# A change to a kernel

A Trainium2 kernel in raw Bass. Each change is traced through the code before it is run; then its result is given, and at the end why.

## The inputs

From the reference program:

~~~python
D_MODEL = 1024
BATCH = 1
SEQ = 512
DEPTH = 1
D_MIX = D_MODEL
A_WIDTH = D_MIX // 4
A_GROUPS = 4
A_GROUP_DIM = A_WIDTH // A_GROUPS
A_CHUNK = 128
B_WIDTH = D_MIX // 4
B_EXPAND = 64
B_HEADS = B_WIDTH // B_EXPAND
B_KDIM = B_EXPAND
B_VDIM = B_WIDTH // B_HEADS
B_FDIM = B_HEADS * B_KDIM
B_CHUNK = 128
C_WIDTH = D_MIX - A_WIDTH - B_WIDTH
C_HEAD_DIM = 64
C_HEADS = C_WIDTH // C_HEAD_DIM
C_BLOCK = 128
COL_WIDTHS = (A_WIDTH, A_WIDTH, A_WIDTH,
              B_FDIM, B_FDIM, B_WIDTH, B_WIDTH,
              C_WIDTH, C_WIDTH, C_WIDTH, C_WIDTH, C_HEADS)
D_IN = 3 * A_WIDTH + 2 * B_FDIM + 2 * B_WIDTH + 4 * C_WIDTH + C_HEADS
NORM_EPS = 1e-6
F_FLOOR = 1e-30
DEPTH_2 = 2
GRID_W = 64
BLOCK_Q = 128
EPS = 1e-6
N_BRANCH = 4
A_HEADS = 4
A_DH = 128
A_WIDTH_2 = A_HEADS * A_DH
A_CONV = 3
B_HEADS_2 = 8
B_KV = 2
B_DH = 64
B_WIDTH_2 = B_HEADS_2 * B_DH
ROPE_THETA = 10000.0
C_HEADS_2 = 8
C_DH = 64
C_WIDTH_2 = C_HEADS_2 * C_DH
C_WIN_R = 8
C_WIN_C = 16
D_HEADS = 4
def setup_inputs(seed=0):
    out = dict(first_inputs(seed))
    for name, value in second_inputs(seed + 1).items():
        if name != "x":
            out[name + "_2"] = value
    return out
def setup_inputs(seed=0):
    import zlib
    import numpy as np
    out = dict(_drawn_inputs(seed))
    spreads = {}
    factors = {'gmlp_ln_g': 8.0,
     'gmlp_ln_b': 8.0,
     'gmlp_b_s': 2.868,
     'hgrn_onorm_g': 3.458,
     'a_norm_g_2': 6.76,
     'b_qnorm_g_2': 8.0,
     'b_knorm_g_2': 8.0,
     'c_rpb_2': 51.767,
     'd_lambda_k1_2': 3.116,
     'd_subln_g_2': 4.403,
     'norm2_g_2': 2.961,
     'final_g_2': 8.186}
    for name, (base, spread) in spreads.items():
        noise = np.random.default_rng([zlib.crc32(name.encode()), seed]).standard_normal(out[name].shape)
        drawn = base * np.exp(spread * noise) if base else spread * noise
        out[name] = jnp.asarray(drawn.astype(out[name].dtype))
    for name, factor in factors.items():
        out[name] = (out[name] * factor).astype(out[name].dtype)
    return out
~~~

## The kernel

This version passes the check below. Parts that the changes do not touch are left out, as marked.

~~~python
from contextlib import ExitStack
import numpy as np
import concourse.bass as bass
from concourse import mybir
F32 = mybir.dt.float32
F32R = mybir.dt.float32r
BF16 = mybir.dt.bfloat16
U32 = mybir.dt.uint32
ACT = mybir.ActivationFunctionType
ALU = mybir.AluOpType
AX = mybir.AxisListType.X
P = 128
SEQ = 512
NT = SEQ // P
# ... lines 15 to 18 left out
BIG = 1e30
# ... lines 20 to 22 left out
DH = 64
SCALE = DH ** -0.5
# ... lines 25 to 45 left out
GATE_ROWS = 36
SPLIT_ROWS = 64 + GATE_ROWS
GATE_BANK = 5
class Block:
    def __init__(self, name, weight, row0, kchunks, col0, cols, orient, src="h", gates=False, order=None, by_tile=False, bank0=0,
                 beside=None):
        self.name, self.weight, self.row0, self.kchunks = name, weight, row0, kchunks
        self.col0, self.cols, self.orient, self.src, self.gates = col0, cols, orient, src, gates
# ... lines 54 to 88 left out
        for half in range(2):
            out[f"G{b}{half}"] = Block(f"G{b}{half}", w, 0, KD, COL2["GL"] + 1024 * b + 512 * half, 512, "feat")
            out[f"U{b}{half}"] = Block(f"U{b}{half}", f"w_up_{'abcd'[b]}_2:{l}", 0, 4, 512 * half, 512, "feat", "y")
    for half in range(2):
        out[f"O{half}"] = Block(f"O{half}", f"w_out_2:{l}", 0, KD, 512 * half, 512, "tok", by_tile=half == 1)
# ... lines 94 to 97 left out
        for half in range(2):
            out[f"FD{f}{half}"] = Block(f"FD{f}{half}", f"w_ffn_down_2:{l}", FFN_COL0[f], n // P, 512 * half,
                                        512, "tok", "y", by_tile=half == 1 and f == len(FFN_COLS) - 1)
# ... lines 101 to 137 left out
class Count:
# ... lines 139 to 143 left out
    def at(self, name):
        return self.seen.get(name, 0)
# ... lines 146 to 154 left out
def by_column(z):
    return z.rearrange("p (r c) -> p c r", c=GRID_C)
def column_rows(z):
    return z.rearrange("p (c r) -> p c r", r=GRID_R)
def diff_items():
    return [dict(kind="diff", h=h, t=t, comp=c, kmax=SEQ, head=h, q=((4 * c + h) // 2, h % 2),
# ... lines 161 to 163 left out
    return [(it["q"], it["k"]) for it in items[::NT]]
def keeps_k(items, g):
    rows = row_groups(items)
# ... lines 167 to 172 stand in the diff
    return [y0 + sum(weighs(it) for it in items[:s]) for s in range(len(items))]
def first_slot(it):
    return NT * (it["h"] % 2) + it["t"]
# ... lines 176 to 184 left out
def scan_step(s):
    h, j, back = s // 8, s % 8 // 2, s % 2
    lo, hi = (0, (j + 1) * P) if back else (j * P, SEQ)
# ... lines 188 to 202 left out
def build(nc, a, out):
# ... lines 204 to 209 left out
    with ctx:
# ... lines 211 to 216 left out
        yH = sb("yH", [P, 4, SEQ], F32R)
        yL = sb("yL", [P, 4, SEQ], F32R)
# ... lines 219 to 224 left out
        ytok = sb("ytok", [P, NT, SEQ])
        tab = sb("tab", [P, BIAS0 + 2 * BIAS_W])
        sbufS = sb("sbufS", [P, 3, SEQ])
        sbufPT = sb("sbufPT", [P, 2, SEQ])
# ... lines 229 to 237 left out
        at = [0]
# ... lines 239 to 261 left out
        lsum = cols(8)
        lsum0 = cols(2 * NT)
        rs = cols(4)
# ... lines 265 to 309 left out
        bank = [ctx.enter_context(nc.psum_tensor(f"bank{i}", [P, SEQ], F32)) for i in range(8)]
        SC, TP, PV = 4, 6, 7
# ... lines 312 to 326 left out
        names = """
            x_tile0 x_tile1 x_tile2 x_tile3 ident_norm consts masks_ready landed0 landed1 landed2 w_hi w_lo groups free0 free1 free2 free3 free4 free5
            act_step dve_step gp_step
            one_set half_ready norm_sq norm_ms norm_sd rstd_ready gained_ready xn_ready xn2_ready tp_done tp_hi tp_free
            left_ready right_ready
            sc_done hi_done split_done k_low_done mx_done ex_done pt_done ptev pv_done y_done
            tab_dma0 tab_dma1 bias_dma0 bias_dma1 table_ready mask_dma v_out v_moved e_done qk_done p_done o_done hh_done
            sq_ready ms_ready sd_ready conv_done conv_tanh merged_ready merged_hi merged_lo qk_ready row_abs row_log rows_ready pad_zero logits_done rowt_done rowt_read mcol_ready
            tanh_ready ropeq_ready y_ready hid_hi hid_ready
# ... lines 336 to 342 stand in the diff
        free = [S[f"free{j}"] for j in range(GATE_BANK + 1)]
        block = ctx.enter_context(nc.Block())
        def wsrc(b, k0, kn):
            name, _, l = b.weight.partition(":")
# ... lines 347 to 350 left out
        def raw_view(u):
            b, k0, kn, _ = units[u]
            return wraw[:, u % RAW_SLOTS, 0:kn * b.cols].rearrange("p (k n) -> p k n", k=kn)
        landed_at, parts_seen = [], [0] * RAW_SLOTS
        for u, (b, _, _, _) in enumerate(units):
            parts_seen[u % RAW_SLOTS] += len(b.parts)
            landed_at.append(16 * parts_seen[u % RAW_SLOTS])
        def w_views(u):
            b, k0, kn, _ = units[u]
# ... lines 360 to 386 left out
        def _(sp):
# ... lines 388 to 390 left out
            def weight(u):
                b, k0, kn, _ = units[u]
# ... lines 393 to 413 left out
        def _(pool):
# ... lines 415 to 488 left out
        def _(pe):
# ... lines 490 to 518 left out
            def dense(l, name, fresh=0, between=None, start=0, stop=None, each=None, hidden=None,
                      by_chunk=None, gated=None):
                b = by_name[(l, name)]
                chunk = n.at("tp") - fresh + sum(kn for _, kn in b.units[:start])
                if b.by_tile:
                    stop = len(b.units) - 2
                for i, (_, kn) in list(enumerate(b.units))[start:stop]:
                    chunk += kn
                    if fresh and not (by_chunk and i == 0):
                        pe.wait_ge(S["tp_free"], chunk)
                    if gated is not None:
                        pe.wait_ge(S["merged_lo"], gated + chunk - n.at("tp"))
                    for t in range(b.banks):
                        group(b, i, t, by_chunk if (i, t) == (0, 0) else None, hidden)
                        if each and (i, t) in each:
                            each[i, t]()
                    if between:
                        between(i)
                if b.by_tile:
                    for i, t in PAIR_ORDER:
                        group(b, stop + i, t)
            def transposes(src, chunks, ready, count, each=0, halves=True, banks=None):
                if count:
                    pe.wait_ge(S[ready], n(ready, count))
                for k in chunks if isinstance(chunks, tuple) else range(chunks):
                    if each:
                        pe.wait_ge(S[ready], n(ready, each))
                    i = n("tp") - 1
                    n("tp_hi", int(halves))
                    if i >= TR_BANKS:
                        pe.wait_ge(S["tp_free"], i - TR_BANKS + 1)
                    dst = bank[banks[k] if banks else SC + i % TR_BANKS]
                    for t in range(NT):
                        mm = pe.transpose(dst[:, t * P:(t + 1) * P], src[:, t, k * P:(k + 1) * P],
                                          ident[:, :])
                    mm.then_inc(S["tp_done"], 1)
            def normed(l, name, last=None, late_right=False):
# ... lines 556 to 558 left out
                for sem, count in (("tp", KD), ("tp_hi", KD), ("xn_ready", NT), ("xn2_ready", NT)):
# ... lines 560 to 580 left out
                def last_right():
                    pe.wait_ge(S["xn2_ready"], right + NT)
                    for k in (4, 5, 6):
                        turn(k, NT - 1).then_inc(S["tp_done"], 1)
# ... lines 585 to 587 left out
                for k in (0, 1, 2, 3):
                    turn(k, NT - 1).then_inc(S["tp_done"], 1)
                if not late_right:
                    last_right()
                for t in range(b.banks):
                    if t:
                        pe.wait_ge(S["tp_free"], c0 + t + 2)
# ... lines 595 to 598 left out
                    if t == 1:
                        for tt in range(NT):
                            mm = turn(7, tt)
                        mm.then_inc(S["tp_done"], 1)
                dense(l, name, KD, start=1)
            def softmax(items, v, side):
                i0 = n("items", len(items)) - len(items)
                nth_y = y_numbers(items, n)
                kind = items[0]["kind"]
                biased = kind in ("nat", "diff")
                pe.wait_ge(S["tp_free"], n.at("tp"))
                pe.wait_ge(S["low_zero"], n("low_zero"))
                for s in range(max(len(items) + 3, len(side))):
                    if s < len(items):
                        it, i = items[s], i0 + s
                        if i >= 2:
                            pe.wait_ge(S["mx_done" if biased else "ex_done"], i - 1)
                        if s in (0, 1):
                            pe.wait_ge(S["ex_done"], i0)
                        kmax, dst = it["kmax"], bank[SC + i % 2]
                        tok = slice(it["t"] * P, (it["t"] + 1) * P)
# ... lines 620 to 624 left out
                        keys = slice(it.get("key0", 0), it.get("key0", 0) + kmax)
                        pe.matmul(dst[:, 0:kmax], q_split[slot][:, tok], k_twice[slot][:, keys], start=True, stop=False)
                        mm = pe.matmul(dst[:, 0:kmax], q_split[slot][:, tok], k_low[slot][:, keys], start=False,
                                       stop=kind != "fox")
                        if kind == "fox":
                            pe.matmul(dst[:, 0:kmax], row_sel[0:SPLIT_ROWS, it["h"]:it["h"] + 1].to_broadcast(
                                [SPLIT_ROWS, P]), row_nm[0:SPLIT_ROWS, 0:kmax], start=False, stop=True)
                            mm = pe.matmul(dst[:, kmax - P:kmax], ident16[:, :], causal16[:, :], start=False, stop=True,
                                           skip_group_check=True)
                        mm.then_inc(S["sc_done"], 1)
                    if s < len(side) and side[s]:
                        group(*side[s])
                    if 2 <= s < len(items) + 2 and weighs(items[s - 2]):
# ... lines 638 to 643 stand in the diff
                            pe.wait_ge(S["ptev"], y)
                        for c in range(it["kmax"] // P):
                            mm = pe.transpose(bank[TP][:, c * P:(c + 1) * P], sbufS[:, y % 3, c * P:(c + 1) * P],
                                              ident[:, :])
                        mm.then_inc(S["pt_done"], 1)
# ... lines 649 to 661 stand in the diff
                if t in (0, 3):
                    return v1[:, c + 2 * (t // 3), :]
                return v2[:, c + t - 1, :]
            def evacuated(b):
                for j in range(b.banks):
                    pe.wait_ge(free[j], b.nth[j] + 1)
            def mlstm(l, side):
                i0 = 32 * l
                for s in range(36):
                    if s < 32:
                        i, (h, j, back, lo, hi) = i0 + s, scan_step(s)
# ... lines 673 to 682 left out
                    if s in SCAN_VALUES:
                        h, t, back = SCAN_VALUES[s]
                        nth = i0 + SCAN_ORDER.index((h, t, back))
                        pe.wait_ge(S["p_done"], i0 + (8 * (h + 1) if back else s))
# ... lines 687 to 693 left out
                        for sj in srcs:
                            mm = pe.matmul(dst[:, 0:P + 1], pmat[:, back, sj, t * P:(t + 1) * P],
                                           v1a[:, sj, h, :], start=sj == srcs[0], stop=sj == srcs[-1])
                        mm.then_inc(S["o_done"], 1)
            def hgrn_keys():
                pe.wait_ge(S["ke_ready"], 1)
                for m in range(3):
                    for g in range(2):
                        mm = pe.transpose(bank[TP + m // 2][:, (2 * (m % 2) + g) * P:(2 * (m % 2) + g + 1) * P],
                                          ke[:, g, m * P:(m + 1) * P], ident[:, :])
                    mm.then_inc(S["keT_done"], 1)
            def hgrn_updates():
                pe.wait_ge(S["keT_read"], 2)
                for m in range(3):
                    for g in range(2):
                        mm = pe.matmul(bank[SC + m // 2][:, (2 * (m % 2) + g) * P:(2 * (m % 2) + g + 1) * P],
                                       keT[:, m, g, :], vi[:, m, g * P:(g + 1) * P], start=True, stop=True)
                    mm.then_inc(S["upd_done"], 1)
            def hgrn_level(lev):
                def level():
# ... lines 714 to 719 left out
                    for h in range(4):
# ... lines 721 to 723 left out
                        for m in range(NT):
                            tok = slice(m * P, (m + 1) * P)
                            mm = pe.matmul(bank[SC + h][:, tok], kl[r, h // 2, tok], ql[r, h // 2, tok], start=True,
                                           stop=True)
                        mm.then_inc(S["lvl_done"], 1)
                return level
            def hgrn_out(*chunks):
                pe.wait_ge(S["lvl_used"], 4 * (LEVELS + 1))
                for m in chunks:
                    if m >= 2:
                        pe.wait_ge(S["ho_read"], 2 * (m - 1))
                    tok = slice(m * P, (m + 1) * P)
                    dst = [bank[SC + 2 * (m % 2) + h % 2][:, (h // 2) * DH:(h // 2 + 1) * DH] for h in range(4)]
                    for h in range(4):
                        mm = pe.matmul(dst[h], ssc[:, h, m, :], vi[:, m, h * DH:(h + 1) * DH], start=True, stop=m == 0)
                        if m:
                            r = slice(DH * (h % 2), DH * (h % 2) + DH)
                            mm = pe.matmul(dst[h], qe[r, h // 2, tok], states[r, m - 1, h // 2, :],
                                           start=False, stop=True)
                    mm.then_inc(S["ho_done"], 1)
            def gmlp():
                pe.wait_ge(S["vn_ready"], 1)
                pe.wait_ge(S["tp_free"], n.at("tp"))
                for g in range(4):
                    mm = pe.matmul(bank[TP + g // 2][:, (g % 2) * 256:(g % 2) * 256 + 256],
                                   gflat[:, g * P:(g + 1) * P], vv[:, :, g * DH:(g + 1) * DH], start=True, stop=True)
                    mm.then_inc(S["mix_done"], 1)
# ... lines 751 to 763 left out
            pe.wait_ge(S["y_done"], n.at("ys"))
# ... lines 765 to 771 left out
            for l in range(DEPTH):
# ... lines 773 to 777 left out
                def logit_rows(i):
                    if i == 0:
                        evacuated(B("BKV")[0])
                        for t in range(NT):
                            mm = pe.transpose(bank[GATE_BANK][0:SPLIT_ROWS, t * P:(t + 1) * P],
                                              gate_tok[:, t, 0:SPLIT_ROWS], ident[:, :])
                        mm.then_inc(S["logits_done"], 1)
                dense(L, "BQ", between=logit_rows)
                def row_columns(i):
                    if i == 0:
                        pe.wait_ge(S["rows_ready"], l + 1)
                        for t in range(NT):
                            for w, row in enumerate((row_w, row_m)):
                                mm = pe.transpose(bank[TP][:, (2 * t + w) * GATE_ROWS:(2 * t + w + 1) * GATE_ROWS],
                                                  row[:, t * P:(t + 1) * P], ident[0:GATE_ROWS, 0:GATE_ROWS])
                        mm.then_inc(S["rowt_done"], 1)
# ... lines 794 to 801 left out
                pe.wait_ge(S["tp_free"], n.at("tp"))
# ... lines 803 to 806 left out
                transposes(ytok, 4, "y_ready", NT)
                dense(L, "CK", start=3)
                dense(L, "U00", 4)
# ... lines 810 to 829 stand in the diff
                evacuated(B("DV")[0])
                softmax(diff_items(), v2, side_groups(B("G30", "G31"), done=1, idle=DIFF_IDLE))
                def head(h):
                    transposes(ytok, (h,), "y_ready", 0, each=1, banks=Y_BANKS)
                first = n.at("tp_hi"), n.at("tp")
# ... lines 835 to 841 left out
                for name in ffn_order()[1:]:
                    hidden = None
                    if name.startswith("FD") and name.endswith("0"):
                        banks = B("FU" + name[2])[0].banks
# ... lines 846 to 848 left out
        def _(act):
# ... lines 850 to 854 left out
            def split(u):
                if u >= len(units):
                    return
                b, k0, kn, _ = units[u]
# ... lines 859 to 867 left out
                else:
                    width = kn * b.cols
                    A(wH[:, u % W_SLOTS, 0:width], wraw[:, u % RAW_SLOTS, 0:width], ACT.Copy).then_inc(S["w_hi"], 1)
            def ready(b, t):
                act.wait_ge(S["groups"], group_end(b, t))
            def dense(l, name, evac=None, between=None, start=0, stop=None):
                b = by_name[(l, name)]
                for i in list(range(len(b.units)))[start:stop]:
                    split(b.first_unit + i + LOOK)
                    if between:
                        between(i)
                if evac:
                    for t in range(b.banks):
                        ready(b, t)
                        evac(b, t)
            def copy_to(dst):
                def evac(b, t):
                    A(dst(t), bank[t][:, 0:b.cols] if b.orient == "tok" else bank[t][:, :], ACT.Copy).then_inc(free[t], 1)
                return evac
            def columns_to(dst):
                def evac(b, t):
                    A(column_rows(dst(t)), by_column(bank[t][:, :]), ACT.Copy).then_inc(free[t], 1)
# ... lines 890 to 896 left out
            def tanh_half(b, t, cols):
                scratch_free()
                src = bank[t][:, cols]
                A(tanh_out[0][:, len(taken) % 2, 0:src.shape[1]], src, ACT.Tanh, scale=0.5).then_inc(S["tanh_ready"], 1)
                taken.append((b, t))
            def mean_square(src, dst):
                A(sflat[:, 0:SEQ], src, ACT.Square, scale=D ** -0.5, accum_out=dst).then_inc(S["norm_sq"], 1)
# ... lines 904 to 907 left out
            def last_rows(l, name, then=lambda t: ()):
# ... lines 909 to 911 left out
                for t in range(NT):
                    if t == NT - 1:
                        split(b.first_unit + len(b.units))
                    act.wait_ge(free[t], b.nth[t] + 1)
                    mean_square(x[:, t, SEQ:D], ss[:, t:t + 1])
# ... lines 917 to 931 stand in the diff
                        hi_chunks((5, 6, 7), hH, lambda k: gain[:, k:k + 1], NORM_BANKS)
                    if between:
                        between(i)
                hi_chunks((0, 1, 2, 3, 4), hH, lambda k: gain[:, k:k + 1], NORM_BANKS)
                dense(l, name, evac, rest)
            def gates(side, s):
                if s < len(side) and side[s]:
# ... lines 939 to 941 left out
                    if i == 3 and b.name[0] == "G":
                        half = int(b.name[2])
                        ready(b, t)
                        A(gbuf[:, t, half * SEQ:(half + 1) * SEQ], bank[t][:, :], ACT.Tanh, scale=0.5).then_inc(
                            free[t], 1)
            def second_k(items, g, k):
                ki, half = row_groups(items)[g][1]
                A(k_twice[g % 2][DH:P, :], k[DH * half:DH * half + DH, ki, :], ACT.Copy).then_inc(S["hi_done"], 1)
            def split_rows(items, g, q, k, blocks=(), after=None):
# ... lines 951 to 957 left out
                else:
                    act.wait_ge(S["sc_done"], n.at("items") - len(items) + NT * (g - 1))
                ins = A(q_split[g % 2][r, :], q[r, qi, :], ACT.Copy,
                        scale=1.0 if items[0]["kind"] in ("nat", "diff") else SCALE)
                if not keeps_k(items, g):
                    A(k_twice[g % 2][0:DH, :], k[r, ki, :], ACT.Copy)
                    if items[0]["kind"] == "fox" and g >= 2:
                        return
                    ins = A(k_twice[g % 2][DH:P, :], k[r, ki, :], ACT.Copy)
# ... lines 967 to 972 left out
            def softmax(items, side, q=None, k=None, extra=None):
                i0 = n("items", len(items)) - len(items)
# ... lines 975 to 980 stand in the diff
                        kmax, bias = it["kmax"], nm[:, i % 8:i % 8 + 1]
                        if weighs(it):
                            if y >= 3:
                                act.wait_ge(S["pt_done"], y - 2)
                            if y >= 8:
                                act.wait_ge(S["y_done"], y - 7)
                            dst, total = sbufS[:, y % 3, 0:kmax], lsum[:, y % 8:y % 8 + 1]
                        else:
                            j = first_slot(it)
                            if it["h"] >= 2:
                                act.wait_ge(S["y_done"], nth_y[0] + j + 1)
# ... lines 992 to 996 left out
                        ins.then_inc(S["ex_done"], 1)
                    if 2 <= s < len(items) + 2 and weighs(items[s - 2]):
                        it, y = items[s - 2], nth_y[s - 2]
                        act.wait_ge(S["pt_done"], y + 1)
                        if y >= 2:
                            act.wait_ge(S["pv_done"], y - 1)
                        A(sbufPT[:, y % 2, 0:it["kmax"]], bank[TP][:, 0:it["kmax"]], ACT.Copy).then_inc(S["ptev"], 1)
# ... lines 1004 to 1008 left out
                    if kind == "diff" and 5 <= s < len(items) + 5 and weighs(items[s - 5]):
                        it, y = items[s - 5], nth_y[s - 5]
                        act.wait_ge(S["y_done"], y + 1)
# ... lines 1012 to 1018 left out
            for t in range(NT):
# ... lines 1020 to 1022 left out
                if t == 1:
                    act.wait_ge(S["rstd_ready"], 1)
                    A(xn[:, 0, SEQ:D], x[:, 0, SEQ:D], ACT.Copy, scale=rstd[:, 0:1]).then_inc(S["xn2_ready"], 1)
# ... lines 1026 to 1038 left out
            def gate_exp(i):
                if i == 0:
                    act.wait_ge(S["z_ready"], 1)
                    A(gflat[:, 1024:2048], gflat[:, 0:1024], ACT.Exp, scale=-1.0).then_inc(S["ez_ready"], 1)
# ... lines 1043 to 1144 left out
            for l in range(DEPTH):
# ... lines 1146 to 1157 left out
                def conv_tanh(i):
                    slot = (n("conv_done") - 1) % 2
                    act.wait_ge(S["conv_done"], n.at("conv_done"))
                    A(sbufPT[:, slot, :], sbufS[:, slot, :], ACT.Tanh, scale=0.5).then_inc(S["conv_tanh"], 1)
                def bkv_evac(b, t):
# ... lines 1163 to 1167 left out
                    A(v2b[:, t, :], bank[t][:, P:2 * P], ACT.Copy).then_inc(free[t], 1)
# ... lines 1169 to 1180 left out
                def squares(i):
                    if i == 0:
                        act.wait_ge(S["qk_ready"], 9 * l + 5)
                        for t in range(NT):
# ... lines 1185 to 1188 left out
                            A(sbufS[:, t % 2, :], qraw[:, t, :], ACT.Square).then_inc(S["sq_ready"], 1)
                        n("sq_taken", 2)
                        A(sbufPT[:, 0, :], gflat[:, 2048:2560], ACT.Square).then_inc(S["sq_ready"], 1)
# ... lines 1192 to 1196 left out
                dense(L, "AK", copy_to(lambda t: k1[:, t, :]), between=squares)
                def av_between(i):
                    if i == 1:
# ... lines 1200 to 1211 stand in the diff
                                        bank[SC + c % TR_BANKS][64 * g:64 * g + 64, :], ACT.Copy)
                                if (g, half) != (1, 1):
                                    step(ins)
                        ins.then_inc(S["tp_free"], 1)
# ... lines 1216 to 1218 left out
                dense(L, "AV", lambda b, t: A(v1a[:, t, :, 0:P], bank[t][:, :].rearrange("p (h d) -> p h d", h=4),
                                              ACT.Copy).then_inc(free[t], 1), between=av_between)
                for s in range(36):
                    if s < 32:
                        i, (h, j, back, lo, hi) = 32 * l + s, scan_step(s)
                        if s == 0:
                            act.wait_ge(S["scan_rows"], 32 * (l + 1))
# ... lines 1226 to 1230 left out
                        A(sbufS[:, i % 3, lo:hi], highest[back][:, h, lo:hi], ACT.Exp, bias=wcol[:, col:col + 1],
                          scale=-1.0).then_inc(S["e_done"], 1)
# ... lines 1233 to 1242 left out
                dense(L, "AO", lambda b, t: tanh_half(b, t, slice(0, SEQ)), ln_roots)
                dense(L, "CK", stop=3)
                hi_chunks(4, yH, lambda k: g_anorm[l][:, k:k + 1])
                dense(L, "CK", columns_to(lambda t: k1[:, t, :]), start=3)
                dense(L, "U00")
                dense(L, "U01")
# ... lines 1249 to 1262 stand in the diff
                diff_rows = first_rows(diff_items(), q2, k2, B("DK"), B("U21")[0])
                dense(L, "G30", between=lambda i: [diff_rows(2), diff_rows(3)], stop=1)
# ... lines 1265 to 1268 left out
                def drain(s):
                    if s == 33:
                        head_roots(slice(0, 3))
                    elif s == 35:
                        hi_chunks((0,), yH, lambda k: g_sub[l], Y_BANKS)
# ... lines 1274 to 1277 left out
                def gated_hi(half):
                    def between(i):
                        if i == 0:
                            for t in range(NT):
                                act.wait_ge(S["merged_ready"], n("merged_ready"))
                                A(hH[:, NT * half + t, :], merged[:, t, half * SEQ:(half + 1) * SEQ], ACT.Copy,
                                  scale=0.5).then_inc(S["merged_hi"], 1)
# ... lines 1285 to 1297 left out
                for name in ffn_order():
# ... lines 1299 to 1302 left out
                    elif name[:2] == "FU":
                        def fu_evac(b, t):
                            act.wait_ge(free[b.bank0 + t], b.nth[b.bank0 + t] + 1)
                            A(yH[:, t, :], sbufS[:, t % 2, :], ACT.Copy).then_inc(S["hid_hi"], 1)
# ... lines 1307 to 1315 left out
        def _(dve):
            n = Count()
            V = nc.vector
            def then(ins):
                ins.then_inc(S["dve_step"], 1)
                dve.wait_ge(S["dve_step"], n("dve_step"))
            def split(u):
                if u >= len(units):
                    return
                b, k0, kn, _ = units[u]
# ... lines 1326 to 1345 left out
            def dense(l, name, evac=None, between=None, start=0, stop=None):
                b = by_name[(l, name)]
                for i in list(range(len(b.units)))[start:stop]:
                    split(b.first_unit + i + LOOK)
                    if between:
                        between(i)
                if evac:
                    for t in range(b.banks):
                        ready(b, t)
                        evac(b, t)
# ... lines 1356 to 1385 left out
            def reciprocal_root(t, root):
                dve.wait_ge(S["norm_sd"], n("norm_sd"))
                V.reciprocal(rstd[:, t:t + 1], root[:, t:t + 1]).then_inc(S["rstd_ready"], 1)
# ... lines 1389 to 1398 left out
            def last_rows(l, name, each=xn_rows, between=None):
# ... lines 1400 to 1409 left out
                each(1)
                each(2)
# ... lines 1412 to 1429 stand in the diff
                        lo_chunks((5, 6, 7), hH, hL, lambda k: gain[:, k:k + 1], NORM_BANKS)
                    if between:
                        between(i)
                lo_chunks((0, 1, 2, 3), hH, hL, lambda k: gain[:, k:k + 1], NORM_BANKS)
                for t, right in rights:
                    xn_right(t, right)
                lo_chunks((4,), hH, hL, lambda k: gain[:, k:k + 1], NORM_BANKS)
                dense(l, name, evac, rest)
            tanhs = [0]
            tanh_out = [sbufPT]
# ... lines 1440 to 1461 left out
            def split_rows(items, g, q, k):
                (qi, half), (ki, _) = row_groups(items)[g]
                r, other = slice(DH * half, DH * half + DH), slice(DH * (1 - half), DH * (1 - half) + DH)
# ... lines 1465 to 1480 left out
            def nat_table(h, kinds):
                if kinds[0] == 0:
                    dve.wait_ge(S[f"bias_dma{h % 2}"], n(f"bias{h % 2}", 16))
                for j in kinds:
# ... lines 1485 to 1487 left out
                    ins = V.scalar_tensor_tensor(out=column_rows(nat_tables[h % 2][j]), in0=bias, scalar=1.0 / SCALE,
# ... lines 1489 to 1493 left out
            def softmax(l, items, side, q=None, k=None, extra=None):
                i0 = n("items", len(items)) - len(items)
                nth_y = y_numbers(items, n)
# ... lines 1497 to 1503 stand in the diff
                        total = lsum0[:, j:j + 1] if it["comp"] else lsum[:, y % 8:y % 8 + 1]
                        src = bank[PV][:, 0:w]
                        dve.wait_ge(S["pv_done"], y + 1)
                        then(V.reciprocal(r, total))
                        if kind == "fox":
                            dst = merged[:, it["t"], SEQ + it["y"]:SEQ + it["y"] + w]
                            V.scalar_tensor_tensor(out=dst, in0=src, scalar=r, in1=dst, op0=ALU.mult,
                                                   op1=ALU.mult).then_inc(S["y_done"], 1)
                        else:
                            dst = ytok[:, it["t"], it["y"]:it["y"] + w]
                            V.tensor_scalar(dst, src, r, None, ALU.mult).then_inc(S["y_done"], 1)
                    if s < len(items):
                        it, i, y = items[s], i0 + s, nth_y[s]
                        kmax, lowest = it["kmax"], nm[:, i % 8:i % 8 + 1]
                        if kind == "diff" and it["comp"] == 0 and it["t"] == 0:
                            dve.wait_ge(S[f"tab_dma{it['h'] % 2}"], n(f"tab{it['h'] % 2}", 16))
                        if i >= 8:
                            dve.wait_ge(S["ex_done"], i - 7)
                        dve.wait_ge(S["sc_done"], i + 1)
                        if kind in ("nat", "diff"):
# ... lines 1524 to 1532 left out
                            if kind == "nat":
                                table = nat_tables[it["h"] % 2][NAT_TYPE[it["t"]]][:, ::-1]
                            else:
                                table = alibi_tables[it["h"] % 2][:, it["t"] * P:it["t"] * P + SEQ][:, ::-1]
                            V.tensor_tensor_reduce(biased, bank[SC + i % 2][:, 0:kmax], table, -SCALE, BIG, ALU.add, ALU.min,
                                                   lowest).then_inc(S["mx_done"], 1)
# ... lines 1539 to 1544 stand in the diff
                        dve.wait_ge(S["ex_done"], i0 + s)
                        then(V.reciprocal(c, lsum[:, y % 8:y % 8 + 1]))
                        then(V.scalar_tensor_tensor(out=c, in0=c, scalar=lsum0[:, j:j + 1], in1=lam[l], op0=ALU.mult,
                                                    op1=ALU.mult))
                        V.scalar_tensor_tensor(out=sbufS[:, y % 3, :], in0=sbufS[:, y % 3, :], scalar=c,
# ... lines 1550 to 1554 left out
                    if kind == "nat" and s % NT in (0, 3) and s // NT + 1 < HEADS:
# ... lines 1556 to 1558 left out
                    if s < len(side) and side[s] and side[s][2] == 1:
                        b, u, _ = side[s]
# ... lines 1561 to 1577 left out
            def gated_lo(half):
                def between(i):
                    if i == 0:
                        for t in range(NT):
                            dve.wait_ge(S["merged_hi"], n("merged_hi"))
                            k = NT * half + t
                            V.scalar_tensor_tensor(out=hL[:, k, :], in0=merged[:, t, half * SEQ:(half + 1) * SEQ],
                                                   scalar=0.5, in1=hH[:, k, :].bitcast(F32), op0=ALU.mult,
                                                   op1=ALU.subtract).then_inc(S["merged_lo"], 1)
# ... lines 1587 to 1879 left out
            for l in range(DEPTH):
# ... lines 1881 to 2024 left out
                for s in range(36):
                    if s < 32:
                        i, (h, j, back, lo, hi) = 32 * l + s, scan_step(s)
                        dve.wait_ge(S["m_done"], i + 1)
# ... lines 2029 to 2053 left out
                    if s % 4 == 1:
                        b, u, _ = side_groups(B("G00", "G01"), B("CQ")[0])[s]
                        split(b.first_unit + u + LOOK)
                y_g, _, mean = per_group(yflat, yflat, st32c[:, 0:16], 16)
                def ln_mean(i):
                    if i == 1:
                        group_sums(st32c[:, 0:16], yflat, 16)
                        then(V.tensor_scalar(st32c[:, 0:16], st32c[:, 0:16], 1.0 / P, None, ALU.mult))
                        V.tensor_tensor(y_g, y_g, mean, ALU.subtract).then_inc(S["ms_ready"], 1)
# ... lines 2063 to 2073 left out
                def ao_evac(b, t):
                    silu(ytok[:, t, :], ytok[:, t, :], b, t)
                    evacuated(b, t)
                    z, _, r = per_group(ytok[:, t, :], ytok[:, t, :], st32b[:, 4 * t:4 * t + 4], 4)
# ... lines 2078 to 2080 left out
                lo_chunks(4, yH, yL, lambda k: g_anorm[l][:, k:k + 1])
                dense(L, "CK", start=3)
                dense(L, "U00", merge(L, 0, 0))
                dense(L, "U01", merge(L, 0, 1))
# ... lines 2085 to 2091 stand in the diff
                nat_rows = first_rows(nat_items(), q1, k1)
                if l == 0:
                    dve.wait_ge(S["mask_dma"], 48)
                def table0_and_rows(i):
                    if i < 2:
                        nat_table(0, ((0, 1), (2,))[i])
                    nat_rows(i)
# ... lines 2099 to 2105 stand in the diff
                diff_rows = first_rows(diff_items(), q2, k2)
                dense(L, "G30", between=lambda i: [diff_rows(2), diff_rows(3)], stop=1)
                def by_head(z, heads):
# ... lines 2109 to 2147 left out
                for name in ffn_order():
# ... lines 2149 to 2152 left out
                    elif name[:2] == "FU":
                        def hid_lo(t):
                            dve.wait_ge(S["hid_hi"], n("hid_hi"))
                            V.tensor_tensor(yL[:, t, :], sbufS[:, t % 2, :], yH[:, t, :].bitcast(F32),
                                            ALU.subtract).then_inc(S["hid_ready"], 1)
                        def fu_evac(b, t):
                            if t >= 2:
                                dve.wait_ge(S["hid_ready"], n.at("hid_hi"))
                            V.scalar_tensor_tensor(out=sbufS[:, t % 2, :], in0=bank[b.bank0 + t][:, :], scalar=0.5,
                                                   in1=ytok[:, t, :], op0=ALU.mult, op1=ALU.mult).then_inc(
# ... lines 2163 to 2176 left out
def constants():
# ... lines 2178 to 2184 left out
    nat = np.where(inside[:, ::-1], f(0), f(-BIG)).astype(f)
    tok = np.arange(SEQ)
# ... lines 2187 to 2242 left out
~~~

## The check

Each version is built for the chip and then run in the instruction-level simulator with its race detector on. The run must end, and the outputs must be finite and agree with the reference within bounds. A version can fail by a data race, a semaphore race, a deadlock, NaN or inf, wrong values, a read of memory that it has not written, or a refusal by the build. The simulator fills memory that was never written with NaN and refuses most reads of bytes that still belong to an earlier tile.

## Change 1, to the kernel above

~~~diff
--- before.py
+++ after.py
@@ -167,6 +167,11 @@
     return g >= 2 and rows[g][1] == rows[g - 2][1]
 def weighs(it):
     return not (it["kind"] == "diff" and it["comp"] == 0)
+def by_feature(kind):
+    return kind in ("gqa", "nat")
+def feature_rows(it):
+    own = DH * (it["h"] % 2)
+    return slice(own, own + DH), slice(DH - own, 2 * DH - own), it["h"] // 2, slice(it["t"] * P, (it["t"] + 1) * P)
 def y_numbers(items, n):
     y0 = n.at("ys")
     n("ys", sum(weighs(it) for it in items))
@@ -336,7 +341,7 @@
             z_ready ez_ready ln_ready lb_ready d_ready ed_ready lvl_ready lvl_done lvl_used
             ke_ready keT_done keT_read upd_done st_ready ho_done ho_read late gin gsq gin2 sq_taken
             vn_ready mix_done lam_dot lam_exp out_done a_ready y_squared low_zero
-            scan_out scan_rows m_done
+            scan_out scan_rows m_done p_scaled half_moved
         """.split()
         S = {n: ctx.enter_context(nc.semaphore(n)) for n in names}
         landed = [S["landed0"], S["landed1"], S["landed2"]]
@@ -638,6 +643,8 @@
                         it, y = items[s - 2], nth_y[s - 2]
                         if kind == "diff":
                             pe.wait_ge(S["a_ready"], n("a_ready"))
+                        elif by_feature(kind):
+                            pe.wait_ge(S["p_scaled"], n("p_scaled"))
                         else:
                             pe.wait_ge(S["ex_done"], i0 + s - 1)
                         if y >= 1:
@@ -649,13 +656,22 @@
                     if 3 <= s < len(items) + 3 and weighs(items[s - 3]):
                         it, y = items[s - 3], nth_y[s - 3]
                         pe.wait_ge(S["ptev"], y + 1)
-                        if y >= 1:
+                        if by_feature(kind) and s >= 4:
+                            if s >= 3 + NT:
+                                pe.wait_ge(S["y_done"], y + 1 - NT)
+                        elif y >= 1:
                             pe.wait_ge(S["y_done"], y)
                         nk = it["kmax"] // P
                         c0, w = it["v"]
                         for c in range(nk):
+                            if by_feature(kind):
+                                half = slice(DH * (c % 2), DH * (c % 2) + DH)
+                                keys = nat_values(it["t"], c) if kind == "nat" else v[:, c, :]
+                                mm = pe.matmul(bank[PV][half, it["t"] * P:(it["t"] + 1) * P], keys[:, c0:c0 + w],
+                                               sbufPT[:, y % 2, c * P:(c + 1) * P], start=c < 2, stop=c >= nk - 2)
+                                continue
                             mm = pe.matmul(bank[PV][:, 0:w], sbufPT[:, y % 2, c * P:(c + 1) * P],
-                                           (nat_values(it["t"], c) if kind == "nat" else v[:, c, :])[:, c0:c0 + w],
+                                           v[:, c, c0:c0 + w],
                                            start=c == 0, stop=c == nk - 1)
                         mm.then_inc(S["pv_done"], 1)
             def nat_values(t, c):
@@ -810,20 +826,18 @@
                 dense(L, "U01")
                 dense(L, "CV")
                 softmax(gqa_items(), v2b, side_groups(B("G10", "G11"), B("DQ")[0]))
-                dense(L, "DQ", start=1, stop=3)
-                pe.wait_ge(S["y_done"], n.at("ys"))
-                transposes(ytok, 4, None, 0)
-                dense(L, "DQ", start=3)
+                dense(L, "DQ", start=1)
+                n("tp", 4)
+                n("tp_hi", 4)
                 dense(L, "U10", 4)
                 dense(L, "U11")
                 dense(L, "DK")
                 evacuated(B("CV")[0])
                 pe.wait_ge(S["v_moved"], 112 * (l + 1))
                 softmax(nat_items(), None, side_groups(B("G20", "G21"), B("DV")[0]))
-                dense(L, "DV", start=1, stop=3)
-                pe.wait_ge(S["y_done"], n.at("ys"))
-                transposes(ytok, 4, None, 0)
-                dense(L, "DV", start=3)
+                dense(L, "DV", start=1)
+                n("tp", 4)
+                n("tp_hi", 4)
                 dense(L, "U20", 4)
                 dense(L, "U21")
                 dense(L, "G30", stop=1)
@@ -917,15 +931,21 @@
                     root(t)
                     for done in then(t):
                         done()
-            def hi_chunks(chunks, dst, scale, banks=None, columns=False):
+            def hi_chunks(chunks, dst, scale, banks=None):
                 for k in chunks if isinstance(chunks, tuple) else range(chunks):
                     i = n("tp") - 1
-                    act.wait_ge(S["tp_done"], i + 1)
+                    act.wait_ge(S["tp_done"], n("tp_done"))
                     src = bank[banks[k] if banks else SC + i % TR_BANKS]
+                    A(dst[:, k, :], src[:, :], ACT.Copy, scale=scale(k)).then_inc(S["tp_hi"], 1)
+            def turned_hi(columns=False):
+                act.wait_ge(S["y_done"], n.at("ys"))
+                for k in range(4):
+                    n("tp")
                     if columns:
-                        A(by_column(dst[:, k, :]), column_rows(src[:, :]), ACT.Copy).then_inc(S["tp_hi"], 1)
+                        hi = A(by_column(yH[:, k, :]), column_rows(ytok[:, k, :]), ACT.Copy)
                     else:
-                        A(dst[:, k, :], src[:, :], ACT.Copy, scale=scale(k)).then_inc(S["tp_hi"], 1)
+                        hi = A(yH[:, k, :], ytok[:, k, :], ACT.Copy)
+                    hi.then_inc(S["tp_hi"], 1)
             def normed(l, name, gain, evac=None, between=None):
                 def rest(i):
                     if i == 0:
@@ -975,6 +995,11 @@
                 nth_y = y_numbers(items, n)
                 kind = items[0]["kind"]
                 for s in range(max(len(items) + 5, len(side))):
+                    if 4 <= s < len(items) + 4 and by_feature(kind):
+                        y = nth_y[s - 4]
+                        own, other, g, tok = feature_rows(items[s - 4])
+                        act.wait_ge(S["pv_done"], y + 1)
+                        A(ytok[own, g, tok], bank[PV][other, tok], ACT.Copy).then_inc(S["half_moved"], 1)
                     if s < len(items):
                         it, i, y = items[s], i0 + s, nth_y[s]
                         act.wait_ge(S["mx_done"], i + 1)
@@ -1200,12 +1225,12 @@
                         conv_tanh(4)
                         for k in range(4):
                             c = n("tp") - 1
-                            act.wait_ge(S["tp_done"], c + 1)
+                            act.wait_ge(S["tp_done"], n("tp_done"))
                             A(q2[:, k, :], bank[SC + c % TR_BANKS][:, :], ACT.Copy).then_inc(S["tp_free"], 1)
                     elif i == 2:
                         conv_tanh(5)
                         c = n("tp") - 1
-                        act.wait_ge(S["tp_done"], c + 1)
+                        act.wait_ge(S["tp_done"], n("tp_done"))
                         for g in range(2):
                             for half in range(2):
                                 ins = A(k2b[64 * half:64 * half + 64, g, :],
@@ -1249,14 +1274,14 @@
                 dense(L, "CV", copy_to(lambda t: v1[:, t, :]), first_rows(gqa_items(), q2, k2b, (), B("U01")[0]))
                 softmax(gqa_items(), side_groups(B("G10", "G11"), B("DQ")[0]), q2, k2b)
                 dense(L, "DQ", start=1, stop=3)
-                hi_chunks(4, yH, lambda k: 1.0)
+                turned_hi()
                 dense(L, "DQ", copy_to(lambda t: q2[:, t, :]), start=3)
                 dense(L, "U10")
                 dense(L, "U11")
                 dense(L, "DK", copy_to(lambda t: k2[:, t, :]), first_rows(nat_items(), q1, k1, B("CK"), B("U11")[0]))
                 softmax(nat_items(), side_groups(B("G20", "G21"), B("DV")[0]), q1, k1)
                 dense(L, "DV", start=1, stop=3)
-                hi_chunks(4, yH, None, columns=True)
+                turned_hi(columns=True)
                 dense(L, "DV", copy_to(lambda t: v2[:, t, :]), start=3)
                 dense(L, "U20")
                 dense(L, "U21")
@@ -1412,18 +1437,22 @@
                 add(3)
                 split(b.first_unit + len(b.units))
                 each(3)
-            def lo_chunks(chunks, hi, lo, scale, banks=None, columns=False):
+            def lo_chunks(chunks, hi, lo, scale, banks=None):
                 for k in chunks if isinstance(chunks, tuple) else range(chunks):
                     i = n("tp") - 1
                     dve.wait_ge(S["tp_hi"], n("tp_hi"))
                     src = bank[banks[k] if banks else SC + i % TR_BANKS]
-                    if columns:
-                        V.tensor_tensor(by_column(lo[:, k, :]), column_rows(src[:, :]),
-                                        by_column(hi[:, k, :].bitcast(F32)), ALU.subtract).then_inc(S["tp_free"], 1)
-                        continue
                     V.scalar_tensor_tensor(out=lo[:, k, :], in0=src[:, :], scalar=scale(k),
                                            in1=hi[:, k, :].bitcast(F32), op0=ALU.mult, op1=ALU.subtract).then_inc(
                         S["tp_free"], 1)
+            def turned_lo(columns=False):
+                for k in range(4):
+                    n("tp")
+                    dve.wait_ge(S["tp_hi"], n("tp_hi"))
+                    lo, y, hi = yL[:, k, :], ytok[:, k, :], yH[:, k, :].bitcast(F32)
+                    if columns:
+                        lo, y, hi = by_column(lo), column_rows(y), by_column(hi)
+                    V.tensor_tensor(lo, y, hi, ALU.subtract).then_inc(S["tp_free"], 1)
             def normed(l, name, gain, evac=None, between=None, rights=()):
                 def rest(i):
                     if i == 0:
@@ -1497,7 +1526,13 @@
                 a0 = n.at("a_ready")
                 kind = items[0]["kind"]
                 for s in range(max(len(items) + 4, len(side) + 1)):
-                    if 4 <= s < len(items) + 4 and weighs(items[s - 4]):
+                    if 4 <= s < len(items) + 4 and by_feature(kind):
+                        y = nth_y[s - 4]
+                        own, _, g, tok = feature_rows(items[s - 4])
+                        dve.wait_ge(S["half_moved"], n("half_moved"))
+                        V.tensor_tensor(ytok[own, g, tok], ytok[own, g, tok], bank[PV][own, tok], ALU.add).then_inc(
+                            S["y_done"], 1)
+                    elif 4 <= s < len(items) + 4 and weighs(items[s - 4]):
                         it, y = items[s - 4], nth_y[s - 4]
                         w, r = it["v"][1], rs[:, y % 4:y % 4 + 1]
                         j = first_slot(it)
@@ -1539,6 +1574,12 @@
                         else:
                             V.tensor_reduce(lowest, bank[SC + i % 2][:, 0:kmax], AX, ALU.max, negate=True).then_inc(
                                 S["mx_done"], 1)
+                    if 1 <= s <= len(items) and by_feature(kind):
+                        it, y = items[s - 1], nth_y[s - 1]
+                        r, p = rs[:, y % 4:y % 4 + 1], sbufS[:, y % 3, 0:it["kmax"]]
+                        dve.wait_ge(S["ex_done"], i0 + s)
+                        then(V.reciprocal(r, lsum[:, y % 8:y % 8 + 1]))
+                        V.tensor_scalar(p, p, r, None, ALU.mult).then_inc(S["p_scaled"], 1)
                     if 1 <= s <= len(items) and items[s - 1]["comp"] == 1:
                         it, y = items[s - 1], nth_y[s - 1]
                         c, j = weight1[:, y % 2:y % 2 + 1], first_slot(it)
@@ -2085,7 +2126,7 @@
                 dense(L, "CV", between=first_rows(gqa_items(), q2, k2b))
                 softmax(l, gqa_items(), side_groups(B("G10", "G11"), B("DQ")[0]), q2, k2b)
                 dense(L, "DQ", start=1, stop=3)
-                lo_chunks(4, yH, yL, lambda k: 1.0)
+                turned_lo()
                 dense(L, "DQ", start=3)
                 dense(L, "U10", merge(L, 1, 0))
                 dense(L, "U11", merge(L, 1, 1))
@@ -2099,7 +2140,7 @@
                 dense(L, "DK", between=table0_and_rows)
                 softmax(l, nat_items(), side_groups(B("G20", "G21"), B("DV")[0]), q1, k1)
                 dense(L, "DV", start=1, stop=3)
-                lo_chunks(4, yH, yL, None, columns=True)
+                turned_lo(columns=True)
                 dense(L, "DV", start=3)
                 dense(L, "U20", merge(L, 2, 0))
                 dense(L, "U21", merge(L, 2, 1))
~~~

### Trace

1. The diff, hunk by hunk.
- Helpers: `by_feature` (gqa, nat) and `feature_rows`, giving `own`, `other`, `g = h // 2`, `tok`.
- Semaphores `p_scaled` and `half_moved` are added.
- PE transposes of `sbufS` wait on `p_scaled` instead of `ex_done`.
- PE value matmuls: new `y_done` wait; output goes to `bank[PV][half, t*P:(t+1)*P]`, `half` by `c % 2`.
- PE program: two `transposes(ytok, 4, None, 0)` and their `y_done` waits are removed; `n("tp", 4)`, `n("tp_hi", 4)` stand in.
- ACT: `hi_chunks` counts `tp_done` separately; `turned_hi` copies `ytok` to `yH`.
- ACT softmax: copy from `bank[PV][other, tok]` to `ytok[own, g, tok]`.
- ACT `av_between`: waits use `n("tp_done")`. Two calls become `turned_hi`.
- DVE: `turned_lo`; an add from `bank[PV][own, tok]`; in-place scaling of `sbufS` by `rs`. Two calls become `turned_lo`.

2. Item order. `row_groups` takes `items[::NT]` and ACT waits `NT * (g - 1)`, so four consecutive items share a head: item j has h = j // 4, t = j % 4. Item j has number y = y0 + j, since `weighs` holds for gqa and nat. The list builders are left out.

3. PV values. With `kmax` = 512, nk = 4: c = 0 writes partitions 0:64 with start, c = 1 writes 64:128 with start, c = 2 and 3 accumulate with stop. The Trainium skill, PSUM — Partial Sum Buffer, states that a first matmul clears bits, not data, over the bank on the quadrants it writes. The c = 1 start clears quadrants 2 and 3 only, so c = 2 still adds onto c = 0. Earlier items' columns keep their data. Shapes: stationary [128, 64], moving [128, 128], output [64, 128] at partition 0 or 64, both legal column positions. The sum of halves is the full product, and the arithmetic holds.

4. PE waits before writing bank 7. For s = 3 (j = 0) the `elif` applies: `pe.wait_ge(S["y_done"], y)`. For s = 4, 5, 6 (j = 1, 2, 3) `by_feature(kind) and s >= 4` is true and `s >= 3 + NT` = 7 is false, so there is no `y_done` wait. For s = 7 (j = 4): `y + 1 - NT` = y0 + 1, item 0 done. For j = 17: y0 + 14, item 13 done. For j = 31: y0 + 28, item 27 done. Each wait covers the item with the same t and therefore the same columns. Byte reuse is closed by that line.

5. Readers of bank 7. ACT at step s = j + 4: `act.wait_ge(S["pv_done"], y + 1)`, then it reads `bank[PV][other, tok]`. DVE at s = j + 4 waits `half_moved`, then reads `bank[PV][own, tok]`. For even h, ACT reads partitions 64:128 and DVE 0:64; for odd h the reverse. Within one item DVE follows ACT by semaphore.

6. Does anything order PE's write of item j+1 after the reads of item j? Take j = 0. PE at s = 4 writes columns 128:256 on partitions 0:64 and 64:128, all four quadrants. Its printed waits in that step: `mx_done`/`ex_done` for the score bank, `p_scaled` for item 2, `ptev` ≥ y2 for the transposes, `ptev` ≥ y1 + 1 for the value matmuls.
- `ptev` y1 + 1 comes from ACT's copy of item 1 at ACT step 3 (`items[s - 2]`). ACT's bank-7 copy for item 0 is the first instruction of ACT step 4, later in its stream.
- `ex_done` ≥ i − 1 at s = 4 is the exp of item 2, ACT step 2.
- `p_scaled` for item 2 comes from DVE step 3 (`items[s - 1]`). DVE's add for item 0 is in DVE step 4.
- `mx_done` ≥ i − 1 is item 2, DVE step 2.
None of these follows either read of item 0.

7. The reverse order: do the reads of item 0 wait for PE's write of item 1? ACT waits `pv_done` ≥ y0 + 1, item 0 only. Its earlier waits are `pt_done` for item 1 (PE step 3) and `mx_done` for item 3, which traces to `sc_done` at PE step 3. DVE's add waits on `half_moved` alone. So ACT's read of columns 0:128 and DVE's read after it are unordered with PE's write of columns 128:256 in the same bank. `bank[PV]` is [128, 512] fp32, 2048 bytes a partition, exactly one bank. The same page says two engines on one bank and quadrant collide even at disjoint columns, and that guards go by bank and quadrant, not address. The removed wait `y_done` ≥ y was that guard. This is a PSUM bank conflict, and it repeats for every j from 0 to 30.

8. ACT against DVE. ACT's copy for item j+1 waits only on `pv_done`; DVE's add for item j may be in flight. Within a head they are on opposite halves. At j = 3 → 4, DVE reads `own` = 0:64 (h = 0) and ACT reads `other` = 0:64 (h = 1): the same quadrants, unordered, a second conflict, met later.

9. Scaling of `sbufS`. DVE waits `ex_done` ≥ i0 + s, the exp of item s − 1, which writes `sbufS[:, y % 3]` and `lsum`. `then(...)` orders the reciprocal before its use as pointer scalar. PE counts `n("p_scaled")` once per item, 32 per softmax, matching DVE. ACT's overwrite of the slot waits `pt_done` ≥ y − 2, which follows `p_scaled` of y − 3. `lsum[:, y % 8]` reuse waits `y_done` ≥ y − 7. These close.

10. Counters. PE no longer raises `tp_done` for 8 chunks; ACT's `n("tp_done")` advances only in `hi_chunks` and `av_between`, and `turned_hi` skips it. `tp` advances by 4 on all three engines (`tp_hi` on PE and DVE), so `SC + i % TR_BANKS` stays aligned, and `turned_lo` raises `tp_free` four times for `dense(L, "U10", 4)`. The counts agree in the printed lines.

11. `ytok`, `yH`, `yL`. `turned_hi` waits `y_done` ≥ `n.at("ys")`, all 32 adds. Eight heads by four t cover [128, 4, 512] completely. `turned_lo` waits `tp_hi` per chunk; its two SBUF inputs start at partition 0. The add has one PSUM input, which is allowed. The ACT copy moves 64 partitions between starts 0 and 64, each on dim 0. Overwriting `yH` once followed `tp_done`; `y_done` now follows `pv_done`, raised by matmuls after U01's in program order. The order of the first nat write to `ytok` after `turned_lo` runs through `mx_done` and PE, later on DVE's stream.

12. Weighing. Values, counters and SBUF accesses close. The unordered PE write against ACT and DVE reads of bank 7 (steps 6, 7) arises at the second item of the gqa softmax and exists on every schedule; the conflict of step 8 comes after it. The forecast is a data race on PSUM bank 7.

Verdict before the run: it fails with a data race (chance of passing: 22 in 100).

### Result

The version failed with a data race.

~~~text
PsumBankConflict: PSUM bank conflict (core 0): PE WRITE(bank7) and the earlier Activation READ(bank7) both use PSUM bank 7, partitions 64-95, and nothing orders them: the earlier instruction is Activation instruction #434 and engine PE is only synchronized with Activation instructions through #433.
Prior Instruction I-16147 : ACT Activation wait:S[pv_done]>=33 out=[dt.float32@ytok_set:[[2048, 64], [1, 128]]] in=[dt.float32@bank7_set+32768:[[512, 64], [1, 128]], 0, 1, 0] func=ActivationFunctionType.Copy  update:S[half_moved]++1
Current Instruction I-4638 :  PE Matmult out=[dt.float32@bank7_set+32896:[[512, 64], [1, 128]]] in=[dt.float32@sbufPT_set+640:[[1024, 128], [1, 128]], dt.float32@set2_set+3200:[[6144, 128], [1, 64]]] start_tensor_calc=True stop_tensor_calc=False tile_size=(128, 64) tile_position=(0, 64) 
~~~

## Trying a fix

Steps 6 and 7 found this: ACT's copy of item 0 (`pv_done` >= 33, partitions from 64, columns 0:128) and PE's c = 1 matmul of item 1 (`bank7_set+32896`, column 128, `tile_position` (0, 64)) are unordered. Restoring `y_done` >= `y` covers both readers and step 8's pair.

~~~diff
--- before.py
+++ after.py
@@ -657,8 +657,5 @@
                         it, y = items[s - 3], nth_y[s - 3]
                         pe.wait_ge(S["ptev"], y + 1)
-                        if by_feature(kind) and s >= 4:
-                            if s >= 3 + NT:
-                                pe.wait_ge(S["y_done"], y + 1 - NT)
-                        elif y >= 1:
+                        if y >= 1:
                             pe.wait_ge(S["y_done"], y)
                         nk = it["kmax"] // P
~~~

PE now writes bank 7 only after DVE's add of the previous item, which follows ACT's copy through `half_moved`; the next `pv_done` therefore also follows that add, closing step 8. The new wait reaches back only to the tops of ACT and DVE step j + 4, whose printed waits need PE step j + 3, so no cycle appears. What remains is a fault in left-out lines or in the new turned copies, hidden until now. Chance of passing: 80 in 100.

The patched version passed the check.

The pass confirms that restoring the wait ends the conflict without a deadlock in the simulator; the patched version was not run on a chip. It cures the fault and gives up the overlap of PE's value matmuls with the previous item's reads. "closing step 8" is false: `mx_done` already ordered that pair. No run tested the turned copies alone.

## Why change 1 failed

The rule is in the Trainium skill, PSUM — Partial Sum Buffer: two engines on one bank and quadrant collide even at disjoint columns. Before the change `pe.wait_ge(S["y_done"], y)` protected bank 7 for every item after the first; a wait on the item with the same t guards the bytes but not the bank. On a chip an overlap raises a collision error and corrupts reads (not run).

The trace in hindsight. Steps 6 and 7 decided it, and they hold. Steps 3 and 8 each hold a false claim; neither changes the verdict. Step 2 inferred the item order from `items[::NT]` with the builders left out; the message's columns 0:128 then 128:256, and `other` = 64:128, fit it. Step 3 took `kmax` = 512 for both kinds. The message's `stop_tensor_calc=False` at c = 1 bears it out for gqa, but for nat `nat_values` at t = 3 and c = 3 would read `v1[:, 5, :]`, beyond the four token tiles of 512 tokens, so a nat item there has at most two chunks; with two, each half is one matmul and the sum of halves still holds. Step 8 is false: before ACT's copy for item 4 at its step 8, ACT has waited in step 7 on `mx_done` of item 7, which DVE raises in its step 7 after the add for item 3, and the same holds at every head change, so that pair is ordered; step 12 repeats the error.

To carry over. When a change packs several items into different columns of one PSUM bank and relaxes the writer's wait to the item with the same columns, check that each PE write is still ordered against every ACT and DVE read of that bank and quadrant, whatever the columns.
